# A change to a kernel

A Trainium2 kernel in Tile for eight cores. Each change is traced through the code before it is run; then its result is given, and at the end why.

## The inputs

From the reference program:

~~~python
D_MODEL = 2048
BATCH = 1
SEQ = 256
DEPTH = 1
FOX_HEADS = 8
FOX_HEAD_DIM = 128
FOX_BLOCK = 128
GDN_HEADS = 8
GDN_HEAD_DIM = 128
GDN_CONV = 4
GDN_CHUNK = 64
MLSTM_HEADS = 8
MLSTM_QK_DIM = 64
MLSTM_V_DIM = 128
MLSTM_CHUNK = 64
D_FF = 5632
FFN_CONV = 3
N_BRANCH = 3
EPS = 1e-6
FOX_W = FOX_HEADS * FOX_HEAD_DIM
GDN_W = GDN_HEADS * GDN_HEAD_DIM
MLSTM_QK_W = MLSTM_HEADS * MLSTM_QK_DIM
MLSTM_V_W = MLSTM_HEADS * MLSTM_V_DIM
IN_SPLITS = (
    ("fox_q", FOX_W), ("fox_k", FOX_W), ("fox_v", FOX_W), ("fox_f", FOX_HEADS),
    ("gdn_qkv", 3 * GDN_W), ("gdn_z", GDN_W), ("gdn_b", GDN_HEADS), ("gdn_a", GDN_HEADS),
    ("ml_q", MLSTM_QK_W), ("ml_k", MLSTM_QK_W), ("ml_v", MLSTM_V_W),
    ("ml_i", MLSTM_HEADS), ("ml_f", MLSTM_HEADS), ("ml_o", MLSTM_V_W),
    ("gate", N_BRANCH * D_MODEL),
)
D_IN = sum(w for _, w in IN_SPLITS)
kernel_name = "hybrid_fox_gdn_mlstm_convffn"
~~~

The reference program's inputs, by name, type and shape, before any split over the cores:

~~~text
x: bfloat16 [1, 256, 2048]
norm_mix_g: bfloat16 [1, 2048]
w_in: bfloat16 [1, 2048, 16424]
fox_f_bias: bfloat16 [1, 8]
gdn_conv_w: bfloat16 [1, 4, 3072]
gdn_a_log: bfloat16 [1, 8]
gdn_dt_bias: bfloat16 [1, 8]
gdn_norm_g: bfloat16 [1, 128]
ml_i_bias: bfloat16 [1, 8]
ml_f_bias: bfloat16 [1, 8]
ml_norm_g: bfloat16 [1, 128]
gate_bias: bfloat16 [1, 6144]
w_fox_proj: bfloat16 [1, 1024, 2048]
w_gdn_proj: bfloat16 [1, 1024, 2048]
w_ml_proj: bfloat16 [1, 1024, 2048]
w_out: bfloat16 [1, 2048, 2048]
norm_ffn_g: bfloat16 [1, 2048]
w_up: bfloat16 [1, 2048, 11264]
ffn_conv_w: bfloat16 [1, 3, 11264]
w_down: bfloat16 [1, 5632, 2048]
norm_final_g: bfloat16 [2048]
~~~

## The kernel

This version passes the check below.

~~~python
from concourse import mybir
import concourse.bass as bass
from concourse.masks import make_identity
BF = mybir.dt.bfloat16
F32 = mybir.dt.float32
A = mybir.AluOpType
AF = mybir.ActivationFunctionType
X = mybir.AxisListType.X
EPS = 1e-6
GROUP = [list(range(8))]
AX = ("core_a", "core_b", "hbm")
NEG = -1e30
def input_shard_spec():
    return {
        "fox_f_bias": (None, AX),
        "gdn_a_log": (None, AX),
        "gdn_dt_bias": (None, AX),
        "ml_i_bias": (None, AX),
        "ml_f_bias": (None, AX),
        "w_fox_proj": (None, None, AX),
        "w_gdn_proj": (None, None, AX),
        "w_ml_proj": (None, None, AX),
        "w_out": (None, None, AX),
        "w_down": (None, None, AX),
        "norm_ffn_g": (None, AX),
        "norm_final_g": (AX,),
    }
def kernel(tc, ins, outs):
    nc = tc.nc
    with tc.sbuf_pool(name="wt", bufs=1) as wt, tc.sbuf_pool(name="sb", bufs=1) as sb, \
            tc.sbuf_pool(name="rot", bufs=2) as rot, \
            tc.psum_pool(name="mm", bufs=3) as pmm, tc.psum_pool(name="sm", bufs=5) as psm, \
            tc.manual_schedule(engines={mybir.EngineType.PE}):
        body(tc, nc, ins, outs, wt, sb, rot, pmm, psm)
def body(tc, nc, ins, outs, wt, sb, rot, pmm, psm):
    V, S, G, T = nc.vector, nc.scalar, nc.gpsimd, nc.tensor
    pid = nc.partition_id()
    x = ins["x"][0]
    w_in = ins["w_in"][0]
    w_up = ins["w_up"][0]
    def mmp(shape=(128, 256), dt=F32):
        return pmm.tile(list(shape), dt, name="mmt", tag="mm")
    def smp(shape, dt=F32):
        return psm.tile(list(shape), dt, name="smt", tag="sm")
    def ag(dst, src, stream):
        with tc.collective(replica_groups=GROUP, shared_outs=[dst], sems=1, stream=stream) as cc:
            (recv,) = cc.sems
            nd = len(src.shape)
            names = "abcd"[: nd - 1]
            pat = "R p " + " ".join(names) + " -> S p R " + " ".join(names)
            inc = cc.remote_dma_broadcast_einops(dst, src, remote_sem=recv, repeat=pat)
            cc.wait_inc(recv, 16, acquire=[dst])
    xt = wt.tile([128, 2, 2048], BF, name="xt", tag="xt")
    for hf in range(2):
        for t in range(2):
            nc.sync.dma_start(out=xt[:, t, hf * 1024:(hf + 1) * 1024],
                              in_=x[t * 128:(t + 1) * 128, hf * 1024:(hf + 1) * 1024])
    idf = sb.tile([128, 128], F32, name="idf")
    make_identity(nc, idf[:])
    idb = sb.tile([128, 128], BF, name="idb")
    V.tensor_copy(out=idb[:], in_=idf[:])
    stg = sb.tile([64, 128], BF, name="stg")
    V.memset(stg[:], 0.0)
    sga = sb.tile([16, 128], BF, name="sga")
    dum = sb.tile([1, 1], F32, name="dum")
    V.memset(dum[:], 0.0)
    S.activation(out=dum[:], in_=dum[:], func=AF.Tanh)
    nc.scalar.dma_start(out=sga[:], in_=ins["norm_mix_g"][0].rearrange("(k p) -> k p", p=128))
    cw = ins["gdn_conv_w"][0].rearrange("j (t c) -> j t c", t=3)
    for j in range(4):
        nc.gpsimd.dma_start(out=stg[16 + 3 * j:19 + 3 * j, :], in_=cw[j, :, bass.ds(pid * 128, 128)])
    nc.gpsimd.dma_start(out=stg[28:29, :], in_=ins["gdn_norm_g"][0:1, :])
    nc.gpsimd.dma_start(out=stg[29:30, :], in_=ins["ml_norm_g"][0:1, :])
    nc.gpsimd.dma_start(out=stg[36:38, :], in_=ins["norm_ffn_g"][0].rearrange("(k p) -> k p", p=128))
    prm = sb.tile([128, 6], BF, name="prm")
    V.memset(prm[:], 0.0)
    for i, n in ((4, "ml_f_bias"), (2, "gdn_dt_bias"), (5, "gdn_a_log"), (0, "fox_f_bias"), (3, "ml_i_bias")):
        nc.gpsimd.dma_start(out=prm[:, i:i + 1], in_=ins[n][0:1, 0:1].partition_broadcast(128).rearrange("a b c -> a (b c)"))
    sgb = sb.tile([6, 128], BF, name="sgb")
    wk = w_in.rearrange("(k p) c -> p k c", p=128)
    chain = []
    def bulk(out, in_, depth=2):
        i = nc.sync.dma_start(out=out, in_=in_)
        if len(chain) >= depth:
            tc.add_manual_dep(i.ins, chain[-depth].ins.name,
                              mybir.DependencyInfo(mybir.DependencyClass.Sync, mybir.DependencyReason.DATA),
                              reason="bound the loads in flight")
        chain.append(i)
    def wload(name, parts):
        n = sum(p[1] for p in parts)
        t = wt.tile([128, 16, n], BF, name=name, tag=name)
        o = 0
        for off, w in parts:
            bulk(t[:, :, o:o + w], wk[:, :, bass.ds(pid * w + off, w)])
            o += w
        return t
    w_gk = wload("w_gk", [(3080 + 1024, 128)])
    goff = pid * 1024 + (pid + 5) // 8 * 8 + (pid + 4) // 8 * 1024 + (pid + 2) // 8 * 1040 + (pid + 1) // 8 * 16
    w_grp = [wt.tile([128, 2, 16, 256], BF, name=f"w_grp{i}", tag=f"grp{i}") for i in range(2)]
    wsa = sb.tile([128, 16, 40], BF, name="wsa")
    for i in range(4):
        bulk(w_grp[i // 2][:, i % 2], wk[:, :, bass.ds(goff + 256 * i, 256)])
        if i == 0:
            nc.sync.dma_start(out=wsa[:, :, 0:8], in_=wk[:, :, 3072:3080])
            nc.sync.dma_start(out=wsa[:, :, 8:24], in_=wk[:, :, 7176:7192])
            nc.sync.dma_start(out=wsa[:, :, 24:40], in_=wk[:, :, 9240:9256])
    w_qk = wload("w_qk", [(7192, 64), (7704, 64)])
    gb = ins["gate_bias"][0].rearrange("(b c) -> b c", b=3)
    for b in range(3):
        nc.sync.dma_start(out=sgb[2 * b:2 * b + 2, :],
                          in_=gb[b, bass.ds(pid * 256, 256)].rearrange("(j p) -> j p", p=128))
    BO = (2, 0, 1)
    w_gate = {b: wload(f"w_gate{b}", [(10280 + 2048 * b, 256)]) for b in BO}
    w_pr = {}
    for b in BO:
        n = ("w_fox_proj", "w_gdn_proj", "w_ml_proj")[b]
        t = wt.tile([128, 8, 256], BF, name=n + "_t")
        bulk(t[:], ins[n][0].rearrange("(k p) c -> p k c", p=128))
        w_pr[b] = t
    w_o = wt.tile([128, 16, 256], BF, name="w_o", tag="xt")
    for h in range(2):
        bulk(w_o[:, h * 8:h * 8 + 8, :], ins["w_out"][0][h * 1024:(h + 1) * 1024, :].rearrange("(k p) c -> p k c", p=128))
    xs = sb.tile([128, 2, 256], BF, name="xs")
    bulk(xs[:], x[:, bass.ds(pid * 256, 256)].rearrange("(t p) c -> p t c", p=128))
    wuk = w_up.rearrange("(k p) c -> p k c", p=128)
    wua = wt.tile([128, 16, 2, 256], BF, name="wua", tag="grp0")
    for kk in range(2):
        for h in range(2):
            bulk(wua[:, kk * 8:(kk + 1) * 8, h, :], wuk[:, kk * 8:(kk + 1) * 8, bass.ds(pid * 704 + 5632 * h, 256)])
    wub = [wt.tile([128, 8, 2, 448], BF, name=f"wub{kk}", tag=("grp1", "wub1")[kk]) for kk in range(2)]
    def load_wub(kk):
        for h in range(2):
            bulk(wub[kk // 2][:, kk % 2 * 4:kk % 2 * 4 + 4, h, :],
                 wuk[:, kk * 4:(kk + 1) * 4, bass.ds(pid * 704 + 5632 * h + 256, 448)])
    load_wub(0)
    load_wub(1)
    def wu(k, h, i):
        if i < 2:
            return wua[:, k, h, i * 128:(i + 1) * 128]
        return wub[k // 8][:, k % 8, h, (i - 2) * 128:(i - 1) * 128]
    fst = sb.tile([36, 128], BF, name="fst")
    V.memset(fst[:], 0.0)
    fcw = ins["ffn_conv_w"][0].rearrange("j (h c) -> j h c", h=2)
    for j in range(3):
        for h in range(2):
            r0 = (j * 2 + h) * 6
            nc.sync.dma_start(out=fst[r0:r0 + 5, :],
                                in_=fcw[j, h, bass.ds(pid * 704, 640)].rearrange("(a p) -> a p", p=128))
            nc.sync.dma_start(out=fst[r0 + 5:r0 + 6, h * 64:h * 64 + 64],
                                in_=fcw[j, h:h + 1, bass.ds(pid * 704 + 640, 64)])
    gfin = sb.tile([128, 256], BF, name="gfin")
    nc.sync.dma_start(out=gfin[:], in_=ins["norm_final_g"][:].partition_broadcast(128))
    gps0 = smp([128, 16], BF)
    T.transpose(gps0[:], sga[:], idb[0:16, 0:16])
    gmx = sb.tile([128, 16], F32, name="gmx")
    V.tensor_copy(out=gmx[:], in_=gps0[:])
    gmix = gmx[:]
    xT = wt.tile([128, 16, 256], BF, name="xT", tag="xT")
    for k2 in range(8):
        ps = pmm.tile([128, 2, 2, 128], BF, name="xps", tag="mm")
        for kk in range(2):
            for t in range(2):
                k = k2 * 2 + kk
                T.transpose(ps[:, kk, t, :], xt[:, t, k * 128:(k + 1) * 128], idb[:])
        for kk in range(2):
            k = k2 * 2 + kk
            V.tensor_scalar(out=xT[:, k, :], in0=ps[:, kk].rearrange("p a b -> p (a b)"),
                            scalar1=gmix[:, k:k + 1], scalar2=None, op0=A.mult)
    ssx = sb.tile([128, 2, 2], F32, name="ssx")
    junk = wt.tile([128, 1024], BF, name="junk", tag="ybr0")
    for hf in range(2):
        for t in range(2):
            S.activation(out=junk[:], in_=xt[:, t, hf * 1024:(hf + 1) * 1024], func=AF.Square, accum_out=ssx[:, hf, t:t + 1])
    onesf = sb.tile([128, 128], F32, name="onesf")
    V.memset(onesf[:], 1.0)
    halfn = sb.tile([128, 8], F32, name="halfn")
    V.memset(halfn[:], -0.5)
    rstd = sb.tile([128, 2], F32, name="rstd")
    V.tensor_tensor(out=rstd[:], in0=ssx[:, 0, :], in1=ssx[:, 1, :], op=A.add)
    V.tensor_scalar(out=rstd[:], in0=rstd[:], scalar1=1.0 / 2048, scalar2=EPS, op0=A.mult, op1=A.add)
    G.tensor_tensor(out=rstd[:], in0=rstd[:], in1=halfn[:, 0:2], op=A.pow)
    hrstd = sb.tile([128, 2], F32, name="hrstd")
    V.tensor_scalar(out=hrstd[:], in0=rstd[:], scalar1=0.5, scalar2=None, op0=A.mult)
    def bcast(dst, col2):
        ps = smp([128, 2, 128])
        for t in range(2):
            T.matmul(ps[:, t, :], lhsT=col2[:, t:t + 1].to_broadcast([128, 128]), rhs=idf[:], start=True, stop=True)
        V.tensor_copy(out=dst, in_=ps[:].rearrange("p a b -> p (a b)"))
    def proj_T(ps, w, c0, cn):
        for k in range(16):
            T.matmul(ps, lhsT=w[:, k, c0:c0 + cn], rhs=xT[:, k, :], start=(k == 0), stop=(k == 15))
    def proj_tok(ps, w, t, n):
        for k in range(16):
            T.matmul(ps, lhsT=xT[:, k, t * 128:(t + 1) * 128], rhs=w(k), start=(k == 0), stop=(k == 15))
    def filler():
        for h in range(8):
            ps = mmp()
            for k in range(16):
                T.matmul(ps[:], lhsT=w_grp[h // 4][:, h // 2 % 2, k, h % 2 * 128:h % 2 * 128 + 128], rhs=xT[:, k, :],
                         start=(k == 0), stop=(k == 15))
                if k == 15:
                    V.tensor_tensor(out=snd[:, h, :], in0=ps[:], in1=rb[:], op=A.mult)
                    if h == 7:
                        with tc.collective(replica_groups=GROUP, shared_outs=[rcv[:]], sems=1, stream="a2a") as cc:
                            (recv,) = cc.sems
                            cc.remote_dma_broadcast_einops(rcv[:], snd[:], remote_sem=recv, rearrange="R p S f -> S p R f")
                            cc.wait_inc(recv, 16, acquire=[rcv[:]])
                yield
        ps = mmp()
        for k in range(16):
            T.matmul(ps[:], lhsT=w_qk[:, k, :], rhs=xT[:, k, :], start=(k == 0), stop=(k == 15))
            if k == 15:
                V.tensor_tensor(out=mq[:], in0=ps[0:64, :], in1=rb[0:64, :], op=A.mult)
                V.tensor_tensor(out=mk[:], in0=ps[64:128, :], in1=rb[64:128, :], op=A.mult)
            yield
        for b in BO:
            for j in range(2):
                ps = mmp()
                for k in range(16):
                    T.matmul(ps[:], lhsT=w_gate[b][:, k, j * 128:(j + 1) * 128], rhs=xT[:, k, :], start=(k == 0), stop=(k == 15))
                    if k == 15:
                        gt = rot.tile([128, 256], F32, name="gt", tag="f256", bufs=5)
                        V.tensor_tensor(out=gt[:], in0=ps[:], in1=rb[:], op=A.mult)
                        i = b * 2 + j
                        S.activation(out=thg[:, i, :], in_=gt[:], func=AF.Tanh, scale=0.5, bias=hgb[:, i:i + 1])
                    yield
    snd = wt.tile([128, 8, 256], BF, name="snd", tag="w_gk")
    rcv = wt.tile([128, 8, 256], BF, name="rcv", tag="yall")
    mq = sb.tile([64, 256], BF, name="mq")
    mk = sb.tile([64, 256], BF, name="mk")
    thg = sb.tile([128, 6, 256], BF, name="thg")
    fl = filler()
    given = [0]
    def fill(n):
        for _ in range(n):
            if next(fl, 1) is None:
                given[0] += 1
    def fill_to(n):
        fill(max(0, n - given[0]))
    ps = mmp()
    proj_T(ps[:], w_gk, 0, 128)
    rb = sb.tile([128, 256], F32, name="rb")
    bcast(rb[:], rstd[:])
    xk = sb.tile([128, 256], BF, name="xk")
    V.tensor_tensor(out=xk[:], in0=ps[:], in1=rb[:], op=A.mult)
    pps = smp([128, 64], BF)
    T.transpose(pps[:], stg[:], idb[0:64, 0:64])
    par = sb.tile([128, 64], F32, name="par")
    V.tensor_copy(out=par[:], in_=pps[:])
    diag = sb.tile([128, 12, 128], BF, name="diag")
    def mkdiag(ti, eng):
        for j in range(ti, 12, 3):
            eng.tensor_scalar(out=diag[:, j, :], in0=idb[:], scalar1=par[:, 16 + j:17 + j], scalar2=None, op0=A.mult)
    mkdiag(1, V)
    u = {}
    def conv_silu(nm, src, ti):
        cv = smp([128, 256])
        for j in (3, 2, 1, 0):
            T.matmul(cv[:, 3 - j:256], lhsT=diag[:, j * 3 + ti, :], rhs=src[:, 0:253 + j], start=(j == 3), stop=(j == 0))
        th = rot.tile([128, 256], F32, name="th", tag="f256", bufs=5)
        S.activation(out=th[:], in_=cv[:], func=AF.Tanh, scale=0.5)
        uu = sb.tile([128, 256], BF, name="u" + nm)
        V.scalar_tensor_tensor(out=uu[:], in0=th[:], scalar=1.0, in1=cv[:], op0=A.add, op1=A.mult)
        u[nm] = uu
    def rnorm(nm):
        ssp = smp([128, 2])
        sq = rot.tile([128, 256], BF, name="sq")
        S.activation(out=sq[:], in_=u[nm][:], func=AF.Square)
        for t in range(2):
            T.matmul(ssp[:, t:t + 1], lhsT=sq[:, t * 128:(t + 1) * 128], rhs=onesb[:, 0:1], start=True, stop=True)
        rn = sb.tile([128, 2], F32, name="rn" + nm)
        V.tensor_scalar(out=rn[:], in0=ssp[:], scalar1=4 * EPS, scalar2=None, op0=A.add)
        G.tensor_tensor(out=rn[:], in0=rn[:], in1=halfn[:, 0:2], op=A.pow)
        return rn[:]
    onesb = sb.tile([128, 128], BF, name="onesb")
    V.memset(onesb[:], 1.0)
    zeros = sb.tile([128, 256], F32, name="zeros")
    V.memset(zeros[:], 0.0)
    I32 = mybir.dt.int32
    ii = sb.tile([128, 2, 128], I32, name="ii")
    G.iota(ii[:, 0, :], pattern=[[1, 128]], base=0, channel_multiplier=0)
    G.iota(ii[:, 1, :], pattern=[[0, 128]], base=0, channel_multiplier=1)
    fi = sb.tile([128, 2, 128], F32, name="fi")
    V.tensor_copy(out=fi[:], in_=ii[:])
    xr = sb.tile([128, 128], F32, name="xr")
    V.tensor_tensor(out=ii[:, 0, :], in0=ii[:, 0, :], in1=ii[:, 1, :], op=A.bitwise_xor)
    V.tensor_copy(out=xr[:], in_=ii[:, 0, :])
    up = sb.tile([128, 128], F32, name="up")
    V.tensor_tensor(out=up[:], in0=fi[:, 0, :], in1=fi[:, 1, :], op=A.is_ge)
    sup = sb.tile([128, 128], F32, name="sup")
    V.tensor_tensor(out=sup[:], in0=fi[:, 0, :], in1=fi[:, 1, :], op=A.is_gt)
    slo = sb.tile([128, 128], F32, name="slo")
    V.tensor_tensor(out=slo[:], in0=fi[:, 0, :], in1=fi[:, 1, :], op=A.is_lt)
    cmask = sb.tile([128, 128], BF, name="cmask")
    V.tensor_scalar(out=cmask[:], in0=sup[:], scalar1=NEG, scalar2=None, op0=A.mult)
    lm = sb.tile([128, 7, 128], BF, name="lm")
    gk = [sb.tile([128, 128], BF, name=f"gk{i}") for i in range(2)]
    V.memset(gk[1][:], 0.0)
    for k in range(6, -1, -1):
        g0, g1 = gk[k % 2], gk[(k + 1) % 2]
        V.scalar_tensor_tensor(out=g0[:], in0=xr[:], scalar=float(1 << k), in1=slo[:], op0=A.is_ge, op1=A.mult)
        V.tensor_tensor(out=lm[:, k, :], in0=g1[:], in1=g0[:], op=A.subtract)
    lmT0 = sb.tile([128, 128], F32, name="lmT0")
    V.scalar_tensor_tensor(out=lmT0[:], in0=xr[:], scalar=1.0, in1=sup[:], op0=A.is_equal, op1=A.mult)
    V.tensor_scalar(out=lmT0[:], in0=lmT0[:], scalar1=-1.0, scalar2=None, op0=A.mult)
    mmask = sb.tile([128, 3, 128], F32, name="mmask")
    V.tensor_scalar(out=mmask[:, 0, :], in0=up[:], scalar1=0.125, scalar2=None, op0=A.mult)
    V.memset(mmask[:, 1, :], 0.125)
    V.tensor_scalar(out=mmask[:, 2, :], in0=up[:], scalar1=0.125, scalar2=None, op0=A.mult)
    fill_to(16)
    conv_silu("k", xk, 1)
    sm = sb.tile([128, 2, 5, 8], F32, name="smg")
    for t in range(2):
        ps = smp([128, 40])
        proj_tok(ps[:], lambda k: wsa[:, k, :], t, 40)
        V.tensor_scalar(out=sm[:, t].rearrange("p a b -> p (a b)"), in0=ps[:], scalar1=rstd[:, t:t + 1], scalar2=None, op0=A.mult)
    pre = sb.tile([128, 2, 5], F32, name="pre")
    V.tensor_copy(out=pre[:].unsqueeze(3), in_=sm[:, :, :, bass.ds(pid, 1)])
    for t in range(2):
        V.tensor_tensor(out=pre[:, t, :], in0=pre[:, t, :], in1=prm[:, 0:5], op=A.add)
    sgn = sb.tile([128, 5], F32, name="sgn")
    V.memset(sgn[:], -1.0)
    V.memset(sgn[:, 1:4], 1.0)
    yy = sb.tile([128, 2, 5], F32, name="yy")
    for t in range(2):
        V.tensor_tensor(out=yy[:, t, :], in0=pre[:, t, :], in1=sgn[:], op=A.mult)
    ab = sb.tile([128, 10], F32, name="ab")
    yf = yy[:].rearrange("p a b -> p (a b)")
    V.scalar_tensor_tensor(out=ab[:], in0=yf, scalar=-1.0, in1=yf, op0=A.mult, op1=A.min)
    S.activation(out=ab[:], in_=ab[:], func=AF.Exp)
    ea = sb.tile([128, 1], F32, name="ea")
    S.activation(out=ea[:], in_=prm[:, 5:6], func=AF.Exp)
    S.activation(out=ab[:], in_=ab[:], func=AF.Ln, bias=1.0)
    sp = sb.tile([128, 2, 5], F32, name="sp")
    V.scalar_tensor_tensor(out=sp[:].rearrange("p a b -> p (a b)"), in0=yf, scalar=0.0, in1=ab[:], op0=A.max, op1=A.add)
    gg = sb.tile([128, 2], F32, name="gg")
    V.tensor_scalar(out=gg[:], in0=sp[:, :, 2], scalar1=ea[:], scalar2=-1.0, op0=A.mult, op1=A.mult)
    thb = sb.tile([128, 2], F32, name="thb")
    S.activation(out=thb[:], in_=pre[:, :, 1], func=AF.Tanh, scale=0.5)
    beta = sb.tile([128, 2], F32, name="beta")
    V.tensor_scalar(out=beta[:], in0=thb[:], scalar1=1.0, scalar2=0.5, op0=A.add, op1=A.mult)
    hbeta = sb.tile([128, 2], F32, name="hbeta")
    V.tensor_scalar(out=hbeta[:], in0=beta[:], scalar1=0.5, scalar2=None, op0=A.mult)
    fill_to(32)
    rk = rnorm("k")
    fill_to(44)
    gps = smp([128, 4])
    T.matmul(gps[:, 0:2], lhsT=up[:], rhs=gg[:], start=True, stop=True)
    T.matmul(gps[:, 2:4], lhsT=onesf[:], rhs=gg[:], start=True, stop=True)
    gam = sb.tile([128, 4], F32, name="gam")
    V.tensor_copy(out=gam[:], in_=gps[:])
    eg = sb.tile([128, 2], F32, name="eg")
    S.activation(out=eg[:], in_=gam[:, 0:2], func=AF.Exp)
    gl = sb.tile([128, 2], F32, name="gl")
    V.tensor_tensor(out=gl[:], in0=gam[:, 2:4], in1=gam[:, 0:2], op=A.subtract)
    egl = sb.tile([128, 2], F32, name="egl")
    S.activation(out=egl[:], in_=gl[:], func=AF.Exp)
    fill_to(52)
    gbc = smp([128, 2, 128])
    for t in range(2):
        T.matmul(gbc[:, t, :], lhsT=gg[:, t:t + 1].to_broadcast([128, 128]), rhs=up[:], start=True, stop=True)
    egbc = sb.tile([128, 128], F32, name="egbc")
    S.activation(out=egbc[:], in_=gbc[:, 1, :], func=AF.Exp)
    ETi = sb.tile([128, 2, 128], F32, name="ETi")
    ETs = sb.tile([128, 2, 128], F32, name="ETs")
    Es = sb.tile([128, 2, 128], F32, name="Es")
    for t in range(2):
        V.tensor_scalar(out=ETi[:, t, :], in0=gbc[:, t, :], scalar1=gam[:, t:t + 1], scalar2=0.0, op0=A.subtract, op1=A.min)
        V.tensor_scalar(out=Es[:, t, :], in0=gbc[:, t, :], scalar1=gam[:, t:t + 1], scalar2=0.0, op0=A.subtract, op1=A.max)
    S.activation(out=ETi[:], in_=ETi[:], func=AF.Exp)
    S.activation(out=Es[:], in_=Es[:], func=AF.Exp, scale=-1.0)
    for t in range(2):
        G.tensor_tensor(out=ETs[:, t, :], in0=ETi[:, t, :], in1=sup[:], op=A.mult)
        G.tensor_tensor(out=ETi[:, t, :], in0=ETi[:, t, :], in1=up[:], op=A.mult)
        G.tensor_tensor(out=Es[:, t, :], in0=Es[:, t, :], in1=slo[:], op=A.mult)
    rkb = sb.tile([128, 2], F32, name="rkb")
    V.tensor_tensor(out=rkb[:], in0=rk, in1=beta[:], op=A.mult)
    rkbg = sb.tile([128, 2], F32, name="rkbg")
    V.tensor_tensor(out=rkbg[:], in0=rkb[:], in1=eg[:], op=A.mult)
    rkg = sb.tile([128, 2], F32, name="rkg")
    V.tensor_tensor(out=rkg[:], in0=rk, in1=egl[:], op=A.mult)
    vb = sb.tile([128, 2, 128], BF, name="vb")
    kn = sb.tile([128, 2, 2, 128], BF, name="kn")
    kT = sb.tile([128, 2, 2, 128], BF, name="kT")
    kbg = sb.tile([128, 128], BF, name="kbg")
    kg = sb.tile([128, 128], BF, name="kg")
    MT = sb.tile([128, 2, 128], BF, name="MT")
    AT = sb.tile([128, 2, 128], BF, name="AT")
    TU = [None, None]
    hgb = sb.tile([128, 6], F32, name="hgb")
    gbp = smp([128, 6], BF)
    T.transpose(gbp[:], sgb[:], idb[0:6, 0:6])
    V.tensor_scalar(out=hgb[:], in0=gbp[:], scalar1=0.5, scalar2=None, op0=A.mult)
    hg2 = sb.tile([128, 2], F32, name="hg2")
    V.tensor_scalar(out=hg2[:], in0=par[:, 36:38], scalar1=0.5, scalar2=None, op0=A.mult)
    hgn = sb.tile([128, 1], F32, name="hgn")
    V.tensor_scalar(out=hgn[:], in0=par[:, 28:29], scalar1=0.5, scalar2=None, op0=A.mult)
    for c in range(2):
        kp = smp([128, 128], BF)
        T.transpose(kp[:], u["k"][:, c * 128:(c + 1) * 128], idb[:])
        V.tensor_scalar(out=kn[:, c, 0, :], in0=kp[:], scalar1=rk[:, c:c + 1], scalar2=None, op0=A.mult)
        S.activation(out=kn[:, c, 1, :], in_=kp[:], func=AF.Copy, scale=rkb[:, c:c + 1])
        if c == 0:
            S.activation(out=kg[:], in_=kp[:], func=AF.Copy, scale=rkg[:, c:c + 1])
        else:
            S.activation(out=kbg[:], in_=kp[:], func=AF.Copy, scale=rkbg[:, c:c + 1])
    fill_to(64)
    for c in range(2):
        kp2 = smp([128, 2, 128], BF)
        T.transpose(kp2[:, 0, :], kn[:, c, 0, :], idb[:])
        T.transpose(kp2[:, 1, :], kn[:, c, 1, :], idb[:])
        V.tensor_copy(out=kT[:, c], in_=kp2[:])
    fill_to(70)
    for c in range(2):
        knT, kbT = kT[:, c, 0, :], kT[:, c, 1, :]
        mp = smp([128, 2, 128])
        T.matmul(mp[:, 0, :], lhsT=knT, rhs=kbT, start=True, stop=True)
        T.matmul(mp[:, 1, :], lhsT=kbT, rhs=knT, start=True, stop=True)
        V.tensor_tensor(out=MT[:, c, :], in0=mp[:, 0, :], in1=ETs[:, c, :], op=A.mult)
        M1 = rot.tile([128, 128], F32, name="M1")
        V.tensor_tensor(out=M1[:], in0=mp[:, 1, :], in1=Es[:, c, :], op=A.mult)
        tu = rot.tile([128, 2, 128], BF, name=f"tu{c}")
        t0 = rot.tile([128, 2, 128], F32, name="t0", tag="f256", bufs=5)
        V.tensor_tensor(out=t0[:, 0, :], in0=M1[:], in1=lm[:, 0, :], op=A.mult)
        G.tensor_tensor(out=t0[:, 1, :], in0=MT[:, c, :], in1=lmT0[:], op=A.mult)
        V.tensor_tensor(out=tu[:, 0, :], in0=t0[:, 0, :], in1=idf[:], op=A.add)
        G.tensor_tensor(out=tu[:, 1, :], in0=t0[:, 1, :], in1=idf[:], op=A.add)
        TU[c] = tu
    fill(8)
    for k in range(1, 7):
        pn = [None, None]
        for c in range(2):
            p1 = smp([128, 128])
            T.matmul(p1[:], lhsT=MT[:, c, :], rhs=TU[c][:, 0, :], start=True, stop=True)
            pn[c] = rot.tile([128, 128], BF, name=f"pn{c}")
            V.tensor_tensor(out=pn[c][:], in0=p1[:], in1=lm[:, k, :], op=A.mult)
        fill(4)
        for c in range(2):
            tu = TU[c]
            nt = rot.tile([128, 2, 128], BF, name=f"tu{c}")
            if k < 6:
                p2 = smp([128, 128])
                T.matmul(p2[:], lhsT=tu[:, 1, :], rhs=idb[:], start=True, stop=False)
                T.matmul(p2[:], lhsT=tu[:, 1, :], rhs=pn[c][:], start=False, stop=True)
                S.activation(out=nt[:, 0, :], in_=p2[:], func=AF.Copy)
            p3 = smp([128, 128])
            T.matmul(p3[:], lhsT=idb[:], rhs=tu[:, 1, :], start=True, stop=False)
            T.matmul(p3[:], lhsT=pn[c][:], rhs=tu[:, 1, :], start=False, stop=True)
            V.tensor_copy(out=nt[:, 1, :], in_=p3[:])
            TU[c] = nt
        fill(4)
    TT = [TU[0][:, 1, :], TU[1][:, 1, :]]
    wp = smp([128, 128])
    T.matmul(wp[:], lhsT=kbg[:], rhs=TT[1], start=True, stop=True)
    wT = sb.tile([128, 128], BF, name="wT")
    S.activation(out=wT[:], in_=wp[:], func=AF.Copy, scale=-1.0)
    mkdiag(2, V)
    mkdiag(0, V)
    fill_to(128)
    fp = smp([128, 2])
    T.matmul(fp[:, 0:1], lhsT=up[:], rhs=sp[:, 0, 4:5], start=True, stop=True)
    T.matmul(fp[:, 1:2], lhsT=up[:], rhs=sp[:, 1, 4:5], start=True, stop=False)
    T.matmul(fp[:, 1:2], lhsT=onesf[:], rhs=sp[:, 0, 4:5], start=False, stop=True)
    nF = sb.tile([128, 2], F32, name="nF")
    V.tensor_copy(out=nF[:], in_=fp[:])
    ac = sb.tile([128, 2], F32, name="ac")
    V.tensor_tensor(out=ac[:], in0=nF[:], in1=pre[:, :, 3], op=A.add)
    fill(5)
    abp = smp([128, 2, 128])
    for t in range(2):
        T.matmul(abp[:, t, :], lhsT=ac[:, t:t + 1].to_broadcast([128, 128]), rhs=idf[:], start=True, stop=True)
    Mb = sb.tile([128, 256], F32, name="Mb")
    V.tensor_tensor_scan(out=Mb[:], data0=abp[:].rearrange("p a b -> p (a b)"), data1=zeros[:], initial=0.0, op0=A.max, op1=A.max)
    fill(5)
    mcp = smp([128, 2])
    for t in range(2):
        T.matmul(mcp[:, t:t + 1], lhsT=Mb[0:1, t * 128:(t + 1) * 128], rhs=onesf[0:1, 0:1], start=True, stop=True)
    em = sb.tile([128, 2], F32, name="em")
    V.tensor_tensor(out=em[:], in0=nF[:], in1=mcp[:], op=A.subtract)
    S.activation(out=em[:], in_=em[:], func=AF.Exp)
    WT = sb.tile([128, 384], F32, name="WT")
    V.tensor_scalar(out=WT[:, 0:256], in0=Mb[:], scalar1=ac[:, 0:1], scalar2=0.0, op0=A.subtract, op1=A.max)
    V.tensor_scalar(out=WT[:, 256:384], in0=Mb[:, 128:256], scalar1=ac[:, 1:2], scalar2=0.0, op0=A.subtract, op1=A.max)
    S.activation(out=WT[:], in_=WT[:], func=AF.Exp, scale=-1.0)
    G.tensor_tensor(out=WT[:], in0=WT[:], in1=mmask[:].rearrange("p a b -> p (a b)"), op=A.mult)
    xsp = smp([128, 2, 2, 128], BF)
    for j in range(2):
        for t in range(2):
            T.transpose(xsp[:, j, t, :], xs[:, t, j * 128:(j + 1) * 128], idb[:])
    xsT = sb.tile([128, 2, 256], F32, name="xsT")
    V.tensor_copy(out=xsT[:], in_=xsp[:].rearrange("p j t c -> p j (t c)"))
    xsg = sb.tile([128, 2, 256], F32, name="xsg")
    for j in range(2):
        G.tensor_scalar(out=xsg[:, j, :], in0=xsT[:, j, :], scalar1=par[:, 36 + j:37 + j], scalar2=None, op0=A.mult)
    fill_to(160)
    ybr = [wt.tile([128, 8, 256], BF, name=f"ybr{b}", tag=f"ybr{b}") for b in range(3)]
    ymy = [sb.tile([128, 256], BF, name=f"ymy{b}") for b in range(3)]
    def gdn():
        conv_silu("v", rcv[:, 4, :], 2)
        yield
        conv_silu("q", rcv[:, 3, :], 0)
        tz = rot.tile([128, 256], F32, name="tz", tag="f256", bufs=5)
        S.activation(out=tz[:], in_=rcv[:, 5, :], func=AF.Tanh, scale=0.5)
        zs = sb.tile([128, 256], F32, name="zs")
        V.scalar_tensor_tensor(out=zs[:], in0=tz[:], scalar=1.0, in1=rcv[:, 5, :], op0=A.add, op1=A.mult)
        yield
        vp = smp([128, 2, 128], BF)
        for c in range(2):
            T.transpose(vp[:, c, :], u["v"][:, c * 128:(c + 1) * 128], idb[:])
            S.activation(out=vb[:, c, :], in_=vp[:, c, :], func=AF.Copy, scale=hbeta[:, c:c + 1])
        yield
        vn = sb.tile([128, 2, 128], BF, name="vn")
        p = smp([128, 128])
        T.matmul(p[:], lhsT=TT[0], rhs=vb[:, 0, :], start=True, stop=True)
        V.tensor_copy(out=vn[:, 0, :], in_=p[:])
        rq = rnorm("q")
        crq = sb.tile([128, 2], F32, name="crq")
        V.tensor_scalar(out=crq[:], in0=rq, scalar1=128.0 ** -0.5, scalar2=None, op0=A.mult)
        qgT = sb.tile([128, 128], BF, name="qgT")
        G.tensor_tensor(out=qgT[:], in0=u["q"][:, 128:256], in1=egbc[:], op=A.mult)
        yield
        s1p = smp([128, 128])
        T.matmul(s1p[:], lhsT=kg[:], rhs=vn[:, 0, :], start=True, stop=True)
        s1 = sb.tile([128, 128], BF, name="s1")
        V.tensor_copy(out=s1[:], in_=s1p[:])
        ap_ = smp([128, 2, 128])
        for c in range(2):
            T.matmul(ap_[:, c, :], lhsT=kT[:, c, 0, :], rhs=u["q"][:, c * 128:(c + 1) * 128], start=True, stop=True)
        V.tensor_tensor(out=AT[:], in0=ap_[:], in1=ETi[:], op=A.mult)
        yield
        p = smp([128, 128])
        T.matmul(p[:], lhsT=TT[1], rhs=vb[:, 1, :], start=True, stop=False)
        T.matmul(p[:], lhsT=wT[:], rhs=s1[:], start=False, stop=True)
        V.tensor_copy(out=vn[:, 1, :], in_=p[:])
        yield
        y = [None, None]
        for c in range(2):
            op_ = smp([128, 128])
            if c == 1:
                T.matmul(op_[:], lhsT=qgT[:], rhs=s1[:], start=True, stop=False)
            T.matmul(op_[:], lhsT=AT[:, c, :], rhs=vn[:, c, :], start=(c == 0), stop=True)
            fin_norm(nc, sb, rot, op_, crq[:, c:c + 1], None, EPS, halfn, f"g{c}")
            y[c] = fin_norm.out
        yield
        yield
        yield
        ytp = smp([128, 2, 128], BF)
        for c in range(2):
            T.transpose(ytp[:, c, :], y[c][:], idb[:])
        V.scalar_tensor_tensor(out=ymy[1][:], in0=ytp[:].rearrange("p a b -> p (a b)"), scalar=hgn[:], in1=zs[:], op0=A.mult, op1=A.mult)
        ag(ybr[1][:], ymy[1][:], "g")
        yield
    def mlstm():
        vaug = sb.tile([128, 2, 130], BF, name="vaug")
        V.memset(vaug[:, :, 128:130], 1.0)
        tho = sb.tile([128, 2, 128], F32, name="tho")
        mvp = smp([128, 4, 128], BF)
        for t in range(2):
            T.transpose(mvp[:, t, :], rcv[:, 6, t * 128:(t + 1) * 128], idb[:])
            T.transpose(mvp[:, 2 + t, :], rcv[:, 7, t * 128:(t + 1) * 128], idb[:])
        V.tensor_copy(out=vaug[:, :, 0:128], in_=mvp[:, 0:2, :])
        S.activation(out=tho[:], in_=mvp[:, 2:4, :], func=AF.Tanh, scale=0.5)
        yield
        y = [None, None]
        for t in range(2):
            nps = smp([128, 130])
            if t == 0:
                T.matmul(nps[:], lhsT=smT[:, 0:128], rhs=vaug[:, 0, :], start=True, stop=True)
            else:
                T.matmul(nps[:], lhsT=smT[:, 128:256], rhs=vaug[:, 0, :], start=True, stop=False)
                T.matmul(nps[:], lhsT=smT[:, 256:384], rhs=vaug[:, 1, :], start=False, stop=True)
            dn = rot.tile([128, 1], F32, name="dn")
            V.scalar_tensor_tensor(out=dn[:], in0=nps[:, 128:129], scalar=-1.0, in1=em[:, t:t + 1], op0=A.mult, op1=A.max)
            V.tensor_tensor(out=dn[:], in0=nps[:, 128:129], in1=dn[:], op=A.max)
            V.reciprocal(out=dn[:], in_=dn[:])
            tt = rot.tile([128, 128], F32, name="tt")
            V.scalar_tensor_tensor(out=tt[:], in0=tho[:, t, :], scalar=1.0, in1=nps[:, 0:128], op0=A.add, op1=A.mult)
            fin_norm(nc, sb, rot, tt, dn[:], None, 4 * EPS, halfn, f"m{t}")
            y[t] = fin_norm.out
        yield
        yield
        yield
        ytp = smp([128, 2, 128], BF)
        for c in range(2):
            T.transpose(ytp[:, c, :], y[c][:], idb[:])
        V.tensor_scalar(out=ymy[2][:], in0=ytp[:].rearrange("p a b -> p (a b)"), scalar1=par[:, 29:30], scalar2=None, op0=A.mult)
        ag(ybr[2][:], ymy[2][:], "m")
        yield
    fsp = sb.tile([128, 2], F32, name="fsp")
    V.tensor_scalar(out=fsp[:], in0=sp[:, :, 0], scalar1=128.0 ** 0.5, scalar2=None, op0=A.mult)
    def fox():
        fqT, fkT = rcv[:, 0, :], rcv[:, 1, :]
        sc = 128.0 ** -0.5
        f0 = fsp[:, 0:1].to_broadcast([128, 128])
        f1 = fsp[:, 1:2].to_broadcast([128, 128])
        pT = sb.tile([128, 3, 128], BF, name="pT")
        pes = [None, None]
        for t in range(2):
            n = 128 * (t + 1)
            sp_ = smp([128, 256])
            qs = fqT[:, t * 128:(t + 1) * 128]
            T.matmul(sp_[:, 0:128], lhsT=qs, rhs=fkT[:, 0:128], start=True, stop=False)
            if t == 0:
                T.matmul(sp_[:, 0:128], lhsT=idb[:], rhs=cmask[:], start=False, stop=False)
            T.matmul(sp_[:, 0:128], lhsT=f0, rhs=up[:], start=False, stop=True)
            if t == 1:
                T.matmul(sp_[:, 128:256], lhsT=qs, rhs=fkT[:, 128:256], start=True, stop=False)
                T.matmul(sp_[:, 128:256], lhsT=idb[:], rhs=cmask[:], start=False, stop=False)
                T.matmul(sp_[:, 128:256], lhsT=f0, rhs=onesf[:], start=False, stop=False)
                T.matmul(sp_[:, 128:256], lhsT=f1, rhs=up[:], start=False, stop=True)
            mx = rot.tile([128, 1], F32, name="mx")
            V.tensor_reduce(out=mx[:], in_=sp_[:, 0:n], axis=X, op=A.max)
            V.tensor_scalar(out=mx[:], in0=mx[:], scalar1=-sc, scalar2=None, op0=A.mult)
            pe = rot.tile([128, 256], BF, name="pe")
            rs = rot.tile([128, 1], F32, name="rs")
            S.activation(out=pe[:, 0:n], in_=sp_[:, 0:n], func=AF.Exp, scale=sc, bias=mx[:], accum_out=rs[:])
            V.reciprocal(out=rs[:], in_=rs[:])
            V.tensor_scalar(out=pe[:, 0:n], in0=pe[:, 0:n], scalar1=rs[:], scalar2=None, op0=A.mult)
            pes[t] = pe
            yield
        fv = sb.tile([128, 2, 128], BF, name="fv")
        fvp = smp([128, 2, 128], BF)
        for t in range(2):
            T.transpose(fvp[:, t, :], rcv[:, 2, t * 128:(t + 1) * 128], idb[:])
        V.tensor_copy(out=fv[:], in_=fvp[:])
        yield
        pp = smp([128, 3, 128], BF)
        T.transpose(pp[:, 0, :], pes[0][:, 0:128], idb[:])
        T.transpose(pp[:, 1, :], pes[1][:, 0:128], idb[:])
        T.transpose(pp[:, 2, :], pes[1][:, 128:256], idb[:])
        V.tensor_copy(out=pT[:], in_=pp[:])
        yield
        yp = smp([128, 2, 128])
        T.matmul(yp[:, 0, :], lhsT=fv[:, 0, :], rhs=pT[:, 0, :], start=True, stop=True)
        T.matmul(yp[:, 1, :], lhsT=fv[:, 0, :], rhs=pT[:, 1, :], start=True, stop=False)
        T.matmul(yp[:, 1, :], lhsT=fv[:, 1, :], rhs=pT[:, 2, :], start=False, stop=True)
        V.tensor_copy(out=ymy[0][:], in_=yp[:].rearrange("p a b -> p (a b)"))
        ag(ybr[0][:], ymy[0][:], "f")
        yield
    qk = smp([128, 384])
    T.matmul(qk[:, 0:256], lhsT=mk[:, 0:128], rhs=mq[:], start=True, stop=True)
    T.matmul(qk[:, 256:384], lhsT=mk[:, 128:256], rhs=mq[:, 128:256], start=True, stop=True)
    smT = sb.tile([128, 384], BF, name="smT")
    V.tensor_tensor(out=smT[:], in0=qk[:], in1=WT[:], op=A.mult)
    chains = [gdn(), mlstm(), fox()]
    while chains:
        for c in list(chains):
            try:
                next(c)
            except StopIteration:
                chains.remove(c)
                continue
            fill(3)
    fill(1000)
    ysl = sb.tile([128, 2, 2, 128], BF, name="ysl")
    yall = wt.tile([128, 2, 8, 2, 128], BF, name="yall", tag="yall")
    acc = {}
    for b in BO[0:2]:
        for j in range(2):
            ps = mmp()
            for k in range(8):
                T.matmul(ps[:], lhsT=w_pr[b][:, k, j * 128:(j + 1) * 128], rhs=ybr[b][:, k, :], start=(k == 0), stop=(k == 7))
            t = rot.tile([128, 256], F32, name=f"gy{b}{j}", tag=("hp", "c0")[j], bufs=3)
            V.scalar_tensor_tensor(out=t[:], in0=thg[:, b * 2 + j, :], scalar=1.0, in1=ps[:], op0=A.add, op1=A.mult)
            if b == BO[0]:
                acc[j] = t
            else:
                t2 = rot.tile([128, 256], F32, name=f"ga{j}", tag="f256", bufs=5)
                G.tensor_tensor(out=t2[:], in0=t[:], in1=acc[j][:], op=A.add)
                acc[j] = t2
    b = BO[2]
    for t in range(2):
        ts_ = slice(t * 128, (t + 1) * 128)
        for j in range(2):
            ps = mmp((128, 128))
            for k in range(8):
                T.matmul(ps[:], lhsT=w_pr[b][:, k, j * 128:(j + 1) * 128], rhs=ybr[b][:, k, ts_], start=(k == 0), stop=(k == 7))
            gy = rot.tile([128, 128], F32, name=f"gy{b}{j}", tag="gyl", bufs=4)
            V.scalar_tensor_tensor(out=gy[:], in0=thg[:, b * 2 + j, ts_], scalar=1.0, in1=ps[:], op0=A.add, op1=A.mult)
            V.tensor_tensor(out=ysl[:, t, j, :], in0=gy[:], in1=acc[j][:, ts_], op=A.add)
        ag(yall[:, t], ysl[:, t], f"y{t}")
    x2g = sb.tile([128, 2, 2, 128], BF, name="x2g")
    x2 = sb.tile([128, 2, 256], F32, name="x2")
    ssq = smp([128, 2])
    x2a = wt.tile([128, 2, 8, 2, 128], BF, name="x2a", tag="xT")
    for t in range(2):
        ts_ = slice(t * 128, (t + 1) * 128)
        pj = []
        for j in range(2):
            ps = mmp((128, 128))
            pj.append(ps)
            for k in range(16):
                T.matmul(ps[:], lhsT=w_o[:, k, j * 128:(j + 1) * 128], rhs=yall[:, t, k // 2, k % 2, :], start=(k == 0), stop=(k == 15))
            x2i = V.scalar_tensor_tensor(out=x2g[:, t, j, :], in0=ps[:], scalar=hg2[:, j:j + 1], in1=xsg[:, j, ts_], op0=A.mult, op1=A.add)
        ag(x2a[:, t], x2g[:, t], f"x{t}")
        for j in range(2):
            V.scalar_tensor_tensor(out=x2[:, j, ts_], in0=pj[j][:], scalar=0.5, in1=xsT[:, j, ts_], op0=A.mult, op1=A.add)
    chain.append(x2i)
    chain.append(x2i)
    load_wub(2)
    load_wub(3)
    wd = []
    wdr = ins["w_down"][0].rearrange("(r f) c -> f r c", r=8)
    for i in range(6):
        n = 128 if i < 5 else 64
        if i % 2 == 0:
            wd2 = wt.tile([128, 2, 8, 256], BF, name=f"wd{i}", tag=f"w_gate{BO[i // 2]}")
        t = wd2[:, i % 2]
        bulk(t[0:n], wdr[i * 128:i * 128 + n, :, :])
        wd.append(t)
    ups = {i: pmm.tile([128, 2, 256], F32, name="upt", tag="mm") for i in range(2)}
    def up01(t):
        for i in range(2):
            for h in (1, 0):
                for k in range(16):
                    T.matmul(ups[i][:, h, t * 128:(t + 1) * 128], lhsT=wu(k, h, i), rhs=x2a[:, t, k // 2, k % 2, :],
                             start=(k == 0), stop=(k == 15))
    fps = smp([128, 36], BF)
    T.transpose(fps[:], fst[:], idb[0:36, 0:36])
    fw = sb.tile([128, 3, 2, 6], F32, name="fw")
    V.tensor_copy(out=fw[:].rearrange("p a b c -> p (a b c)"), in_=fps[:])
    up01(0)
    x2q = sb.tile([128, 2, 256], F32, name="x2q", tag="x2q")
    S.activation(out=x2q[:], in_=x2[:], func=AF.Square)
    for t in range(2):
        for j in range(2):
            T.matmul(ssq[:, t:t + 1], lhsT=x2q[:, j, t * 128:(t + 1) * 128], rhs=onesf[:, 0:1], start=(j == 0), stop=(j == 1))
    ssm = sb.tile([128, 2], F32, name="ssm")
    V.tensor_copy(out=ssm[:], in_=ssq[:])
    ssa = sb.tile([128, 8, 2], F32, name="ssa")
    ag(ssa[:], ssm[:], "ss")
    r2 = sb.tile([128, 2], F32, name="r2")
    V.tensor_reduce(out=r2[:], in_=ssa[:].rearrange("p r t -> p t r"), axis=X, op=A.add)
    V.tensor_scalar(out=r2[:], in0=r2[:], scalar1=1.0 / 2048, scalar2=EPS, op0=A.mult, op1=A.add)
    G.tensor_tensor(out=r2[:], in0=r2[:], in1=halfn[:, 0:2], op=A.pow)
    r2b = sb.tile([128, 256], F32, name="r2b")
    bcast(r2b[:], r2[:])
    up01(1)
    dacc = [psm.tile([128, 256], F32, name=f"dacc{t}", tag="sm") for t in range(2)]
    def conv(ps, taps, lo, n):
        hp = rot.tile([128, 258], F32, name="hp", tag="hp", bufs=3)
        s = slice(lo, lo + n)
        V.memset(hp[s, 0:2], 0.0)
        V.tensor_tensor(out=hp[s, 2:258], in0=ps[s, :], in1=r2b[s, :], op=A.mult)
        c0 = rot.tile([128, 256], F32, name="c0", tag="c0", bufs=3)
        S.activation(out=c0[s, :], in_=hp[s, 0:256], func=AF.Copy, scale=taps(0)[s, :])
        V.scalar_tensor_tensor(out=c0[s, :], in0=hp[s, 1:257], scalar=taps(1)[s, :], in1=c0[s, :], op0=A.mult, op1=A.add)
        V.scalar_tensor_tensor(out=c0[s, :], in0=hp[s, 2:258], scalar=taps(2)[s, :], in1=c0[s, :], op0=A.mult, op1=A.add)
        return c0
    wmx = wt.tile([128, 16, 128], BF, name="wmx", tag="w_qk")
    for h in range(2):
        for kk in range(2):
            G.tensor_copy(out=wmx[:, kk * 8:(kk + 1) * 8, h * 64:(h + 1) * 64], in_=wub[kk][:, :, h, 384:448])
    fw5 = sb.tile([128, 3], F32, name="fw5")
    V.tensor_tensor(out=fw5[:], in0=fw[:, :, 0, 5], in1=fw[:, :, 1, 5], op=A.add)
    has = {}
    def mid_ops(i, cg, cu):
        n, lo = (128, 0) if i < 5 else (64, 64)
        th = rot.tile([128, 256], F32, name="fth", tag="f256", bufs=5)
        S.activation(out=th[lo:lo + n, :], in_=cg[lo:lo + n, :], func=AF.Tanh, scale=0.5)
        sg = rot.tile([128, 256], F32, name="fsg", tag="f256", bufs=5)
        V.scalar_tensor_tensor(out=sg[0:n, :], in0=th[lo:lo + n, :], scalar=1.0, in1=cg[lo:lo + n, :], op0=A.add, op1=A.mult)
        hm = rot.tile([128, 256], BF, name="hm")
        V.scalar_tensor_tensor(out=hm[0:n, :], in0=sg[0:n, :], scalar=0.5, in1=cu[0:n, :], op0=A.mult, op1=A.mult)
        ha = wt.tile([128, 8, 256], BF, name="ha", tag=f"ybr{i % 3}")
        ag(ha[0:n], hm[0:n], "h")
        has[i] = ha
    def up(i):
        if i < 5:
            if i < 2:
                ps = ups[i]
            else:
                ps = pmm.tile([128, 2, 256], F32, name="upt", tag="mm")
                for h in (1, 0):
                    for k in range(16):
                        T.matmul(ps[:, h, :], lhsT=wu(k, h, i), rhs=x2a[:, :, k // 2, k % 2, :], start=(k == 0), stop=(k == 15))
            cc = [conv(ps[:, h, :], lambda j: fw[:, j, h, i:i + 1], 0, 128) for h in (1, 0)]
        else:
            ps = mmp()
            for k in range(16):
                T.matmul(ps[:], lhsT=wmx[:, k, :], rhs=x2a[:, :, k // 2, k % 2, :], start=(k == 0), stop=(k == 15))
            cc = [conv(ps[:], lambda j: fw5[:, j:j + 1], 0, 128)] * 2
        mid_ops(i, cc[0], cc[1])
    def down(i, t):
        n = 128 if i < 5 else 64
        for r in range(8):
            T.matmul(dacc[t][:], lhsT=has[i][0:n, r, t * 128:(t + 1) * 128], rhs=wd[i][0:n, r, :],
                     start=(i == 0 and r == 0), stop=(i == 5 and r == 7))
        if i == 0:
            for j in range(2):
                T.matmul(dacc[t][:, j * 128:(j + 1) * 128], lhsT=x2[:, j, t * 128:(t + 1) * 128], rhs=idf[:], start=False, stop=False)
    up(0)
    up(1)
    up(2)
    up(3)
    for i in (0, 1):
        for t in range(2):
            down(i, t)
    up(4)
    down(2, 0)
    down(2, 1)
    up(5)
    down(3, 0)
    down(3, 1)
    down(4, 0)
    down(4, 1)
    ot = wt.tile([128, 2, 8, 256], BF, name="ot", tag="yall")
    for t in range(2):
        down(5, t)
        fm32 = sb.tile([128, 129], F32, name=f"fm{t}")
        fa = wt.tile([128, 8, 129], F32, name=f"fa{t}", tag=("xt", "xT")[t])
        jk = rot.tile([128, 256], F32, name="jk", tag="f256", bufs=5)
        S.activation(out=jk[:], in_=dacc[t][:], func=AF.Square, accum_out=fm32[:, 128:129])
        V.tensor_tensor(out=fm32[:, 0:128].bitcast(BF), in0=dacc[t][:], in1=gfin[:], op=A.mult)
        ag(fa[:], fm32[:], f"fin{t}")
        r3 = sb.tile([128, 2], F32, name=f"r3{t}")
        V.tensor_reduce(out=r3[:, 0:1], in_=fa[:, :, 128:129].rearrange("p r t -> p t r"), axis=X, op=A.add)
        V.tensor_scalar(out=r3[:, 0:1], in0=r3[:, 0:1], scalar1=1.0 / 2048, scalar2=EPS, op0=A.mult, op1=A.add)
        G.tensor_tensor(out=r3[:, 1:2], in0=r3[:, 0:1], in1=halfn[:, 0:1], op=A.pow)
        for q in range(2):
            src = fa[:, q * 4:q * 4 + 4, 0:128].bitcast(BF)
            if q == 0:
                V.tensor_scalar(out=ot[:, t, 0:4], in0=src, scalar1=r3[:, 1:2], scalar2=None, op0=A.mult)
            else:
                S.activation(out=ot[:, t, 4:8], in_=src, func=AF.Copy, scale=r3[:, 1:2])
            (nc.sync, nc.scalar)[q].dma_start(out=outs[0][0, t * 128:(t + 1) * 128, q * 1024:(q + 1) * 1024],
                                              in_=ot[:, t, q * 4:q * 4 + 4].rearrange("p r c -> p (r c)"))
def fin_norm(nc, sb, rot, src, c, zs, eps, halfn, nm):
    V, S, G = nc.vector, nc.scalar, nc.gpsimd
    jk = rot.tile([128, 128], F32, name="nj")
    ss = sb.tile([128, 2], F32, name="ss" + nm)
    S.activation(out=jk[:], in_=src[:], func=AF.Square, accum_out=ss[:, 0:1])
    V.tensor_scalar(out=ss[:, 1:2], in0=ss[:, 0:1], scalar1=c, scalar2=c, op0=A.mult, op1=A.mult)
    V.tensor_scalar(out=ss[:, 1:2], in0=ss[:, 1:2], scalar1=1.0 / 128, scalar2=eps, op0=A.mult, op1=A.add)
    G.tensor_tensor(out=ss[:, 1:2], in0=ss[:, 1:2], in1=halfn[:, 0:1], op=A.pow)
    V.tensor_tensor(out=ss[:, 0:1], in0=ss[:, 1:2], in1=c, op=A.mult)
    y = rot.tile([128, 128], BF, name="ny" + nm[0])
    if zs is None:
        V.tensor_scalar(out=y[:], in0=src[:], scalar1=ss[:, 0:1], scalar2=None, op0=A.mult)
    else:
        V.scalar_tensor_tensor(out=y[:], in0=src[:], scalar=ss[:, 0:1], in1=zs, op0=A.mult, op1=A.mult)
    fin_norm.out = y
~~~

## The check

Each version is built for the chip and then run in the instruction-level simulator with its race detector on. The run must end, and the outputs must be finite and agree with the reference within bounds. A version can fail by a data race, a semaphore race, a deadlock, NaN or inf, wrong values, a read of memory that it has not written, or a refusal by the build. The simulator fills memory that was never written with NaN and refuses most reads of bytes that still belong to an earlier tile. Tile gives a tile its slot at its first write; tiles of one tag take their slots in the order in which the code first writes them, while other ready work may be reordered; a deadlock over slots is found when the kernel is built.

## Change 1, to the kernel above

~~~diff
--- before.py
+++ after.py
@@ -68,10 +68,7 @@
     nc.scalar.dma_start(out=sga[:], in_=ins["norm_mix_g"][0].rearrange("(k p) -> k p", p=128))
     cw = ins["gdn_conv_w"][0].rearrange("j (t c) -> j t c", t=3)
     for j in range(4):
-        nc.gpsimd.dma_start(out=stg[16 + 3 * j:19 + 3 * j, :], in_=cw[j, :, bass.ds(pid * 128, 128)])
-    nc.gpsimd.dma_start(out=stg[28:29, :], in_=ins["gdn_norm_g"][0:1, :])
-    nc.gpsimd.dma_start(out=stg[29:30, :], in_=ins["ml_norm_g"][0:1, :])
-    nc.gpsimd.dma_start(out=stg[36:38, :], in_=ins["norm_ffn_g"][0].rearrange("(k p) -> k p", p=128))
+        nc.scalar.dma_start(out=stg[16 + 3 * j:19 + 3 * j, :], in_=cw[j, :, bass.ds(pid * 128, 128)])
     prm = sb.tile([128, 6], BF, name="prm")
     V.memset(prm[:], 0.0)
     for i, n in ((4, "ml_f_bias"), (2, "gdn_dt_bias"), (5, "gdn_a_log"), (0, "fox_f_bias"), (3, "ml_i_bias")):
@@ -101,6 +98,9 @@
     for i in range(4):
         bulk(w_grp[i // 2][:, i % 2], wk[:, :, bass.ds(goff + 256 * i, 256)])
         if i == 0:
+            nc.sync.dma_start(out=stg[28:29, :], in_=ins["gdn_norm_g"][0:1, :])
+            nc.sync.dma_start(out=stg[29:30, :], in_=ins["ml_norm_g"][0:1, :])
+            nc.sync.dma_start(out=stg[36:38, :], in_=ins["norm_ffn_g"][0].rearrange("(k p) -> k p", p=128))
             nc.sync.dma_start(out=wsa[:, :, 0:8], in_=wk[:, :, 3072:3080])
             nc.sync.dma_start(out=wsa[:, :, 8:24], in_=wk[:, :, 7176:7192])
             nc.sync.dma_start(out=wsa[:, :, 24:40], in_=wk[:, :, 9240:9256])
@@ -167,7 +167,7 @@
             V.tensor_scalar(out=xT[:, k, :], in0=ps[:, kk].rearrange("p a b -> p (a b)"),
                             scalar1=gmix[:, k:k + 1], scalar2=None, op0=A.mult)
     ssx = sb.tile([128, 2, 2], F32, name="ssx")
-    junk = wt.tile([128, 1024], BF, name="junk", tag="ybr0")
+    junk = sb.tile([128, 1024], BF, name="junk", tag="thg")
     for hf in range(2):
         for t in range(2):
             S.activation(out=junk[:], in_=xt[:, t, hf * 1024:(hf + 1) * 1024], func=AF.Square, accum_out=ssx[:, hf, t:t + 1])
@@ -228,7 +228,7 @@
     rcv = wt.tile([128, 8, 256], BF, name="rcv", tag="yall")
     mq = sb.tile([64, 256], BF, name="mq")
     mk = sb.tile([64, 256], BF, name="mk")
-    thg = sb.tile([128, 6, 256], BF, name="thg")
+    thg = sb.tile([128, 6, 256], BF, name="thg", tag="thg")
     fl = filler()
     given = [0]
     def fill(n):
@@ -733,9 +733,9 @@
     V.tensor_reduce(out=r2[:], in_=ssa[:].rearrange("p r t -> p t r"), axis=X, op=A.add)
     V.tensor_scalar(out=r2[:], in0=r2[:], scalar1=1.0 / 2048, scalar2=EPS, op0=A.mult, op1=A.add)
     G.tensor_tensor(out=r2[:], in0=r2[:], in1=halfn[:, 0:2], op=A.pow)
+    up01(1)
     r2b = sb.tile([128, 256], F32, name="r2b")
     bcast(r2b[:], r2[:])
-    up01(1)
     dacc = [psm.tile([128, 256], F32, name=f"dacc{t}", tag="sm") for t in range(2)]
     def conv(ps, taps, lo, n):
         hp = rot.tile([128, 258], F32, name="hp", tag="hp", bufs=3)
~~~

### Trace

1. The hunks in order.
 - Hunk 1: four `cw` loads into `stg` rows 16..27 move from the gpsimd queue to the scalar queue; three loads (rows 28, 29, 36:38) are removed there.
 - Hunk 2: those three reappear on the sync queue, inside `if i == 0`, after the first `w_grp` bulk.
 - Hunk 3: `junk` moves from `wt` tag `ybr0` to `sb` tag `thg`, shape [128,1024] BF.
 - Hunk 4: `thg` gets the explicit tag `thg` in the same pool, bufs=1.
 - Hunk 5: `up01(1)` moves ahead of `bcast(r2b[:], r2[:])`, touching PE order, tags `sm` and `mm`.

2. Hunk 1, operands. `cw[j, :, bass.ds(pid*128,128)]` is [3,128] BF in DRAM; the destination is `stg[16+3j:19+3j, :]`: j=0 rows 16:19, j=1 19:22, j=3 25:28. Both sides are BF, so no cast, which the Trainium skill ties to GpSimd, is needed. The dynamic offset `pid` is already used on sync DMAs such as `wk[:, :, bass.ds(pid * w + off, w)]`. Is it usable on the scalar queue? `pid = nc.partition_id()` is one value used by sync, gpsimd and vector (`sm[:, :, :, bass.ds(pid, 1)]`); no printed line confines it to some engines. ScalarE's first activation, on `dum`, precedes these loads, and none waits on it. Legal on the printed lines.

3. Who writes `stg` before its read? `V.memset(stg[:], 0.0)` comes first, then the four scalar loads, then three sync loads at i=0, then `T.transpose(pps[:], stg[:], idb[0:64, 0:64])`. The moved loads still precede the read in the code, so Tile records RAW on each. The memset overlaps every row, so each load waits for it. Rows 28, 29, 36:38 are disjoint from 16:28. All 64 rows are defined.

4. Hunk 2, can the sync queue stall? The i=0 bulk has chain index 1 (`w_gk` is 0). With depth=2, `len(chain)>=2` is first true for i=1, which waits on `chain[-2]`, the `w_gk` load. The three additions do not enter `chain`, so the chain indices stay. By data they wait on the `stg` memset alone, a VectorE instruction early in the code with no dependence on sync loads. Its predecessor `V.tensor_copy(out=idb[:], in_=idf[:])` depends on `make_identity`, not on DMA. No cycle. PE reads `stg` only after `w_gk` projection, so that order is compatible as well.

5. Hunk 3, slot. Tag `thg`: `junk` is 1024*2 = 2048 B; `thg` is 6*256*2 = 3072 B; the slot is sized to the larger, 3072 B, as before. In `wt`, `ybr0` is still used by `ybr[0]` (8*256*2 = 4096 B) and `ha`. No growth.

6. First-write order on tag `thg`. `junk` is first written by the four Square activations, near the `ssx` lines. `thg` is first written in `filler` at `S.activation(out=thg[:, i, :], ...)`, in step 128+16+16 = 160. The first gate group ends with given=160, so `fill_to(160)` reaches exactly its k=15 step. That is far after `junk`. Does anything read `junk` later? No line does; only `accum_out` is used. Its release needs just the four activations, all earlier on ScalarE, which, apart from one another, wait for `xt` loads only. No deadlock over that slot, and reads of `thg` at `gy` happen after its six slices are written by `fill(1000)`. `thg` is assigned before `fl` runs, so the name exists.

7. `ybr0` without `junk`: `ybr[0]` becomes its first tenant, written by `ag(ybr[0][:], ...)` remotely. Did `junk` give any cross-core protection? It was local. Before, a collective acquiring `ybr0` had to follow a local release; now the slot is fresh. Remote peers write after their own `a2a` receive, which needs each core's `snd`; the collective's own handshake code is not printed, and a fresh slot has fewer obligations. `ybr[1]` and `ybr[2]` are already fresh-slot receivers.

8. Hunk 5, PSUM slots. `sm` has five slots, one bank each, `mm` three: eight banks. `up01(1)` writes `ups[0]`, `ups[1]`, already live, and allocates nothing. Its `start=True` falls on columns 128:256 of each h half while earlier columns are complete: `up01(0)` groups have stopped, so clearing bits in the bank loses no running sum. That holds for h=1 then h=0 also.

9. Does PE manual order now cycle? New order: `ssq` matmuls, `up01(1)`, `bcast` matmuls, then `up(2)`. `up01(1)` needs `x2a[:, 1]`, delivered by `ag(x2a[:, 1], x2g[:, 1], "x1")`, and `wu`; its remote sender work is `w_o` matmuls, ahead on every core. The `wub` loads 2, 3 wait on `x2i`, also ahead; `up01` uses only `wua`. `bcast` needs `r2` from the `ss` collective, whose inputs precede both. Nothing in `up01(1)` reads `r2b`. `bcast` takes an `sm` slot before `dacc`, as before, and `ssq` is released at `ssm`.

10. Readers of `r2b`: `conv` reads `r2b[s, :]`, called from `up(0)` after `bcast`. The name is bound before the call. `ups[0]` is read after both `up01` calls. Does any VectorE work in `bcast` touch a bank under PE writing? Its copy reads its own `sm` tile, separate from `mm` tiles. Closed.

11. Weighing: no arithmetic changes, and every moved write stays ahead of its reader. The riskiest new access is the `junk`/`thg` sharing, closed by `S.activation(out=junk[:], ...)` being junk's only use, long before filler step 160. The forecast is a pass; residual risk lies in the unprinted collective handshake for the fresh `ybr0` slot.

Verdict before the run: it passes the check (chance of passing: 91 in 100).

### Result

The version passed the check.

## Why change 1 passed

A near version deadlocked:

~~~text
concourse.bass_interp.DeadlockException: Deadlock detected!
Tile yall_1230 (needed by I-1333, InstRemoteDMABroadcastHostgenTriggerAnt from kernel.py::46) is waiting for a slot of tag 'yall' (without tag= or offset=, a tile's tag is its name) of pool 'wt' (bufs=1); all of that tag's slots are held by rcv_289.
Tile x2a_1340 (needed by I-1378, InstRemoteDMABroadcastHostgenTriggerAnt from kernel.py::46) is waiting for a slot of tag 'xT' of pool 'wt' (bufs=1); all of that tag's slots are held by xT_215.
Tile junk_273 (needed by I-274, InstActivation from kernel.py::172) is waiting for a slot of tag 'w_gate1' of pool 'wt' (bufs=1); all of that tag's slots are held by w_gate1_171.
[cut]
~~~

From that version to this one:

~~~diff
--- before.py
+++ after.py
@@ -68,5 +68,6 @@
     nc.scalar.dma_start(out=sga[:], in_=ins["norm_mix_g"][0].rearrange("(k p) -> k p", p=128))
     cw = ins["gdn_conv_w"][0].rearrange("j (t c) -> j t c", t=3)
-    nc.scalar.dma_start(out=stg[16:28, :].rearrange("(j t) c -> j t c", j=4), in_=cw[:, :, bass.ds(pid * 128, 128)])
+    for j in range(4):
+        nc.scalar.dma_start(out=stg[16 + 3 * j:19 + 3 * j, :], in_=cw[j, :, bass.ds(pid * 128, 128)])
     prm = sb.tile([128, 6], BF, name="prm")
     V.memset(prm[:], 0.0)
@@ -167,5 +168,5 @@
                             scalar1=gmix[:, k:k + 1], scalar2=None, op0=A.mult)
     ssx = sb.tile([128, 2, 2], F32, name="ssx")
-    junk = wt.tile([128, 1024], BF, name="junk", tag="w_gate1")
+    junk = sb.tile([128, 1024], BF, name="junk", tag="thg")
     for hf in range(2):
         for t in range(2):
@@ -228,5 +229,5 @@
     mq = sb.tile([64, 256], BF, name="mq")
     mk = sb.tile([64, 256], BF, name="mk")
-    thg = sb.tile([128, 6, 256], BF, name="thg")
+    thg = sb.tile([128, 6, 256], BF, name="thg", tag="thg")
     fl = filler()
     given = [0]
~~~

Two tiles now share the one-slot tag `thg`, so the design holds only if `junk` is written first and can be released without anything that waits for `thg`. The rule is the check's: a slot goes at first write, in code order within a tag.

`S.activation(out=junk[:], ...)` stands before `fl = filler()`, and `thg` is first written inside `filler` by `S.activation(out=thg[:, i, :], ...)`. Nothing reads `junk`; only `accum_out` is used. Its four activations need the `xt` loads, so the slot is freed long before yield 160.

The near version gave `junk` the tag `w_gate1`. The order is reversed there: `wload(f"w_gate{b}", ...)` runs earlier in the code, so the weight holds the slot. The message says so: `junk_273` waits, the slot is held by `w_gate1_171`. The rest of the cycle is read from the code: `w_gate1` is freed after its matmuls in `filler`, which stand in fixed PE order behind `bcast(rb[:], rstd[:])`; `rstd` needs `ssx`, which the `junk` activations write. The waits of `yall_1230` and `x2a_1340` are likely downstream. Before change 1, `junk` under `ybr0` was protected the same way: `ybr[0]` is written later.

The trace in hindsight. Step 6 decided it, with the order of first writes, the lack of readers of `junk`, and the count 128+16+16 = 160, which recounts correctly: `fill(5)` twice after `fill_to(128)` gives 138, and `fill_to(160)` then runs the step that writes `thg`.



Step 2 rested on unprinted builder behaviour for a `pid` offset on the scalar queue, and step 7 on the unprinted collective handshake for the fresh `ybr0` slot. The pass settles both for the build and the simulator; a chip run is not run.

To carry over. When a scratch tile is moved onto a one-slot tag, check which tenant is first written in code order, and whether the earlier tenant's release depends on an instruction that writes the later tenant.
